# A change to a kernel

A Trainium2 kernel in raw Bass. Each change is traced through the code before it is run; then its result is given, and at the end why.

## The inputs

From the reference program:

~~~python
D_MODEL = 1024
BATCH = 1
SEQ = 256
DEPTH = 1
CHUNK = 64
Q_BLOCK = 128
N_MEM = 256
EPS = 1e-6
HG_HEADS = 4
HG_DK = 128
HG_DV = 128
HG_WIDTH = HG_HEADS * HG_DK
FOX_HEADS = 8
FOX_DH = 64
FOX_WIDTH = FOX_HEADS * FOX_DH
MEM_HEADS = 4
MEM_DH = 128
MEM_WIDTH = MEM_HEADS * MEM_DH
N_BRANCH = 3
D_FF = 2816
CONV_W = 3
IN_SPLITS = (HG_WIDTH, HG_WIDTH, HG_WIDTH, HG_WIDTH,
             FOX_WIDTH, FOX_WIDTH, FOX_WIDTH, FOX_HEADS,
             MEM_WIDTH, N_BRANCH * D_MODEL)
IN_COLS = 4 * HG_WIDTH + 3 * FOX_WIDTH + FOX_HEADS + MEM_WIDTH + N_BRANCH * D_MODEL
HEAD_DIM = 64
N_DIFF_HEADS = (D_MODEL // 2) // (2 * HEAD_DIM)
N_DIL_HEADS = (D_MODEL // 2) // HEAD_DIM
DIFF_WIDTH = N_DIFF_HEADS * 2 * HEAD_DIM
DIL_WIDTH = N_DIL_HEADS * HEAD_DIM
MIX_WIDTH = DIFF_WIDTH + DIL_WIDTH
D_FF_2 = 256 * ((8 * D_MODEL // 3 + 255) // 256)
DILATED_CONFIGS = ((128, 1), (512, 4), (2048, 16))
NUM_BUCKETS = 32
MAX_DISTANCE = 2048
_drawn_inputs = setup_inputs
def setup_inputs(seed=0):
    out = dict(first_inputs(seed))
    for name, value in second_inputs(seed + 1).items():
        if name != "x":
            out[name + "_2"] = value
    return out
def setup_inputs(seed=0):
    import zlib
    import numpy as np
    out = dict(_drawn_inputs(seed))
    spreads = {}
    factors = {'norm_mix_g': 3.459,
     'norm_mem_g': 8.0,
     'hgrn_lb_logits': 8.0,
     'hgrn_norm_g': 6.749,
     'fox_f_bias': 3.678,
     'fox_q_norm_g': 8.0,
     'fox_k_norm_g': 8.0,
     'mem_q_norm_g': 8.0,
     'mem_k_norm_g': 8.0,
     'norm_ffn_g': 11.135,
     'ffn_conv_b': 15.35,
     'ffn1_norm_2': 10.194,
     'lambda_q1_2': 200.0,
     'lambda_k2_2': 200.0,
     'ffn2_norm_2': 30.248,
     'mix_norm_2': 8.0,
     'lambda_k1_2': 64.0,
     'lambda_q2_2': 3.655,
     'subln_gain_2': 64.0,
     'rel_bias_2': 24.784}
    for name, (base, spread) in spreads.items():
        noise = np.random.default_rng([zlib.crc32(name.encode()), seed]).standard_normal(out[name].shape)
        drawn = base * np.exp(spread * noise) if base else spread * noise
        out[name] = __import__('jax').numpy.asarray(drawn.astype(out[name].dtype))
    for name, factor in factors.items():
        out[name] = (out[name] * factor).astype(out[name].dtype)
    return out
~~~

## The kernel

This version passes the check below. Parts that the changes do not touch are left out, as marked.

~~~python
import concourse.bass as bass
from concourse import mybir
from concourse.alu_op_type import AluOpType as ALU
from contextlib import ExitStack
F32 = mybir.dt.float32
F32R = mybir.dt.float32r
U8 = mybir.dt.uint8
I32 = mybir.dt.int32
ACT = mybir.ActivationFunctionType
AXX = mybir.AxisListType.X
EPS = 1e-6
ROOT = 1024 ** -0.5
# ... lines 13 to 21 left out
EIGHT = tuple(range(8))
# ... lines 23 to 31 left out
        self.banks, self.n = banks, 0
    def take(self):
        self.n += 1
        return self.banks[(self.n - 1) % len(self.banks)]
class Tiles:
    def __init__(self):
        self.at, self.full, self.free = {}, [0] * 8, [0] * 8
    def take(self, key, b, full=True):
        before = self.free[b]
        self.full[b] += full
        self.free[b] += 1
        self.at[key] = (b, self.full[b], self.free[b])
        return before
class Count:
    def __init__(self, sem):
        self.sem, self.n = sem, 0
# ... lines 48 to 100 left out
def v3(x):
    return x.rearrange("p (t n) -> p t n", t=2)
def heads(x, n):
    return x.rearrange("p (h d) -> p h d", h=n)
def build(nc, plan, I, out):
    ctx = ExitStack()
    with ctx:
        def sb(name, n, dt=F32, parts=128):
            return ctx.enter_context(nc.sbuf_tensor(name, [parts, n], dt))
        def sem(name):
            return ctx.enter_context(nc.semaphore(name))
# ... lines 112 to 115 left out
        sm, RB = sb("sm", 704), sb("RB", 256)
# ... lines 117 to 125 left out
        GT, BIGT = FP[:, 0:112], FP[:, 112:6256]
        HG = sb("HG", 5 * 1024)
        Am, Ax = sb("Am", 1024), sb("Ax", 512)
# ... lines 129 to 132 left out
        ps = ctx.enter_context(nc.psum_tensor("ps", [128, 4096], F32))
        bank = [ps[:, 512 * i:512 * i + 512] for i in range(8)]
# ... lines 135 to 139 left out
        raw_in = [sem(f"raw_in{i}") for i in range(NR)]
        first_in = [sem(f"first_in{p}") for p in range(len(PIECES))]
        w1_in = [sem(f"w1_in{p}") for p in range(2)]
        x_in, c_in, vt_in, fb_in, lam_in, masks_in, mem_in, mt_in, gain_in, bias_in, out_st = (
            sem(n) for n in ("x_in", "c_in", "vt_in", "fb_in", "lam_in", "masks_in", "mem_in", "mt_in", "gain_in",
                             "bias_in", "out_st"))
        ff_hi, ff_lo, x0_hi = sem("ff_hi"), sem("ff_lo"), sem("x0_hi")
        xt_hi, xt_lo, mt_hi, mt_lo = (sem(n) for n in ("xt_hi", "xt_lo", "mt_hi", "mt_lo"))
        w0_hi, w0_lo, w1_hi, w1_lo = (sem(n) for n in ("w0_hi", "w0_lo", "w1_hi", "w1_lo"))
        ps_full = [sem(f"ps_full{b}") for b in range(8)]
        ps_free = [sem(f"ps_free{b}") for b in range(8)]
        w_hi, w_lo, turn_hi, down_done, half_done = (sem(n) for n in ("w_hi", "w_lo", "turn_hi", "down_done", "half_done"))
# ... lines 152 to 157 stand in the diff
        lb_sub, lb_exp, steps_set = sem("lb_sub"), sem("lb_exp"), sem("steps_set")
        lam_mul, lam_sum, lam_exp, lam_made = (sem(n) for n in ("lam_mul", "lam_sum", "lam_exp", "lam_made"))
        f_made, k_made, f_ln = (sem(n) for n in ("f_made", "k_made", "f_ln"))
        dec_sub, dec_exp, dec_mul = (sem(n) for n in ("dec_sub", "dec_exp", "dec_mul"))
        ch_sub, ch_exp, ch_mul = (sem(n) for n in ("ch_sub", "ch_exp", "ch_mul"))
        ho_sq, ho_sum, ho_rs, ya_made = (sem(n) for n in ("ho_sq", "ho_sum", "ho_rs", "ya_made"))
        lg_neg, lg_abs, lg_exp, lg_one, lg_ln, lf_made = (
            sem(n) for n in ("lg_neg", "lg_abs", "lg_exp", "lg_one", "lg_ln", "lf_made"))
        fk_made, fq_made = (sem(n) for n in ("fk_made", "fq_made"))
        lf_clear = sem("lf_clear")
        mem_sq, mem_rs, gate_sig = (sem(n) for n in ("mem_sq", "mem_rs", "gate_sig"))
        h_sq, h_sum, h_made = (sem(n) for n in ("h_sq", "h_sum", "h_made"))
        guard, pv_done, comb_made, share_made = sem("guard"), sem("pv_done"), sem("comb_made"), sem("share_made")
        bias_neg, bias_made = sem("bias_neg"), sem("bias_made")
        oa_sq, oa_sum, oa_done, sub_made = (sem(n) for n in ("oa_sq", "oa_sum", "oa_done", "sub_made"))
        mrg_fox, mrg_all, m_hi = (sem(n) for n in ("mrg_fox", "mrg_all", "m_hi"))
        cross_made, up_made, act_made = (sem(n) for n in ("cross_made", "up_made", "act_made"))
        cv_in, cv_out, ff_act, ff_y, y_hi, y_lo = (sem(n) for n in ("cv_in", "cv_out", "ff_act", "ff_y", "y_hi", "y_lo"))
        fin_sq, fin_hn, fin_rs, fin_a, fin_v = (sem(n) for n in ("fin_sq", "fin_hn", "fin_rs", "fin_a", "fin_v"))
        fin_pre, fin_root = sem("fin_pre"), sem("fin_root")
# ... lines 178 to 183 left out
        Q, K, G, E0, E1 = (HG[:, 1024 * j:1024 * j + 1024] for j in range(5))
        E = (E0, E1)
        Qf, Kf = (Q, Iv[:, :]), (K, Vm[:, :])
        QA, KA = BIGT[:, 4096:5120], BIGT[:, 5120:6144]
        QB, KB = Q, K
        ROW = (slice(0, 64), slice(64, 128))
        first = BIGT[:, :].rearrange("p (k n) -> p k n", n=768)
# ... lines 191 to 219 left out
        U = {key: i for i, (key, _) in enumerate(plan)}
        NU = len(plan)
        tiles = Tiles()
        at = tiles.at
        unit_end = {}
        turn_no, first_half = {}, {}
        half_count = [0]
        def full(key):
            return ps_full[at[key][0]], at[key][1]
        def free(key):
            return ps_free[at[key][0]], at[key][2]
        def emptied(key):
            return ps_free[at[key][0]], 1
# ... lines 233 to 238 left out
        def hT_at(k):
            return hTh[:, k * 256:k * 256 + 256], hTl[:, k * 256:k * 256 + 256]
        def x_first(k):
            return first[:, k, 0:256]
        def mem_turned(k):
            return XT[:, k * 256:k * 256 + 256]
        def w_first(k):
            return first[:, k, 256:768]
# ... lines 247 to 254 left out
        def sums(key):
            t = ps[:, 512 * at[key][0]:512 * at[key][0] + 1024].rearrange("p (m s n) -> p m s n", m=2, s=2)
            return t[:, :, 0, :], t[:, :, 1, :]
        def up_no(key):
            return 22 * key[1] + 2 * key[2] + key[3]
        def up_key(n):
# ... lines 261 to 266 stand in the diff
            return yT_at(k) if k < 4 else hT_at(k - 4)
        def turned(a, i):
            return PT[i % 2] if a == 0 else PT[i // 2 % 2] if i < 8 else PT2[i % 6]
        def values_at(a, i):
            return i + 1 if a == 0 else 13 + i // 2 if i < 8 else 9 + i
# ... lines 272 to 287 left out
        def by_token(n):
            return RB[:, :].unsqueeze(1).to_broadcast([128, n, 256])
        def pe_program(pe):
            W, T = Banks(0, 1), Banks(2, 3, 4, 5)
            WF, UP = Banks(0, 1, 6, 7), Banks(0, 6)
            def take(key, b, filled=True):
                before = tiles.take(key, b, filled)
                if before:
                    pe.wait_ge(ps_free[b], before)
                return bank[b]
            def weights(i):
                pe.wait_ge(w_lo, i + 1)
            def three(o, lw, rw, ks, first, last, ready=None):
                (lh, ll), (rh, rl) = lw, rw
                for k in ks:
                    for j, (l, r) in enumerate(((lh, rh), (lh, rl), (ll, rh))):
                        if j == 0 and ready is not None and ready(k) is not None:
                            pe.wait_ge(*ready(k))
                        ins = pe.matmul(o, l(k), r(k), start=first and k == ks[0] and j == 0,
                                        stop=last and k == ks[-1] and j == 2)
                return ins
            def wide(o, lh, ks, first):
                for k in ks:
                    pe.matmul(o, lh(k), hT_both(k), start=first and k == ks[0], stop=False)
            def narrow(o, ll, ks, last):
                for k in ks:
                    ins = pe.matmul(o[:, 256:512], ll(k), hT_at(k)[0], start=False, stop=last and k == ks[-1])
                return ins
            def weight_left(i, n, o):
                s = i % NS
                return (lambda k: wh[s][:, k * n + o:k * n + o + 128], lambda k: wl[s][:, k * n + o:k * n + o + 128])
# ... lines 319 to 327 left out
            def right(src):
                return (lambda k: src(k)[0], lambda k: src(k)[1])
            def rows_out(key, banks, mid=None):
                i, b = U[key], banks.take()
                t = take(key, b)
                weights(i)
                for m in range(2):
                    ins = three(t[:, m * 256:m * 256 + 256], weight_left(i, 256, m * 128), right(hT_at),
                                EIGHT, True, True)
                    if m == 0 and mid:
# ... lines 338 to 343 stand in the diff
            def up_each(*keys):
                for key in keys:
                    b, ts = take_two(key)
                    pe.wait_ge(w_hi, U[key] + 1)
                    for m in range(2):
                        wide(ts[m], weight_left(U[key], 256, m * 128)[0], EIGHT, True)
                    weights(U[key])
                    for m in range(2):
                        ins = narrow(ts[m], weight_left(U[key], 256, m * 128)[1], EIGHT, True)
                    ins.then_inc(ps_full[b], 1)
                    unit_end[U[key]] = full(key)
            def up_both(*keys):
                bs, ts = [0, 0], [None, None]
                for j in range(2):
                    bs[j], ts[j] = take_two(keys[j])
                    pe.wait_ge(w_hi, U[keys[j]] + 1)
                    for m in range(2):
                        wide(ts[j][m], weight_left(U[keys[j]], 256, m * 128)[0], EIGHT, True)
                for j in range(2):
                    weights(U[keys[j]])
                    for m in range(2):
                        ins = narrow(ts[j][m], weight_left(U[keys[j]], 256, m * 128)[1], EIGHT, True)
                    ins.then_inc(ps_full[bs[j]], 1)
                    unit_end[U[keys[j]]] = full(keys[j])
            def toks_out(key, banks, src=hT_at, ready=None, mid=None):
# ... lines 369 to 376 left out
                ins.then_inc(ps_full[b], 1)
                unit_end[i] = full(key)
            def toks_halves(name, banks, mids):
                bs = [banks.take(), banks.take()]
                for r in range(2):
                    i = U[name, r]
                    weights(i)
                    for m in range(2):
                        t = bank[bs[m]] if r else take((name, m), bs[m])
                        ins = three(t[:, :], left(hT_at, m), weight_wide(i, r), EIGHT[4 * r:4 * r + 4], r == 0, r == 1)
                        if r:
                            ins.then_inc(ps_full[bs[m]], 1)
# ... lines 389 to 395 left out
            def turn(key, src, p, n, split=True):
# ... lines 397 to 403 left out
                ins.then_inc(ps_full[b], 1)
# ... lines 405 to 410 left out
            def spread(k):
# ... lines 412 to 419 left out
                ins.then_inc(ps_full[b], 1)
            def norm_pair(key0, key1, k):
                keys = (key0, key1)
                bs = [[WF.take(), WF.take()] for _ in range(2)]
# ... lines 424 to 430 stand in the diff
                    for j in range(2):
                        if not half:
                            ts[j] = [take(keys[j] + (m,), bs[j][m]) for m in range(2)]
                            weights(U[keys[j]])
# ... lines 435 to 443 left out
                        if half:
                            unit_end[U[keys[j]]] = full(keys[j] + (1,))
                            if j == 0:
                                spread(k)
            def up_pair(keys, k):
                bs, ts = [0, 0], [None, None]
                def highs(j, ks, first):
# ... lines 451 to 458 left out
                def lows(j, ks, last):
# ... lines 460 to 462 left out
                    if last:
                        ins.then_inc(ps_full[bs[j]], 1)
                        unit_end[U[keys[j]]] = full(keys[j])
                for j in range(2):
                    bs[j], ts[j] = take_two(keys[j])
                    pe.wait_ge(w_hi, U[keys[j]] + 1)
# ... lines 469 to 483 left out
            ts = [[take(("hg", m, c), bs[c][m]) for c in range(2)] for m in range(2)]
# ... lines 485 to 547 left out
            def hgrn_out():
                for m in range(2):
# ... lines 550 to 562 left out
                    ins.then_inc(ps_full[6 + m], 1)
# ... lines 564 to 580 left out
            pe.matmul(t[:, 128:256], diag[:, 128:256], tri, start=False, stop=True).then_inc(ps_full[b], 1)
            def score_operands(a, i, m, n):
                if a == 0 and i >= 8:
                    kb, q, k = i - 8, G, Am
                else:
                    kb, q, k = i // 2, Qf[i % 2], Kf[i % 2]
                return q[:, kb * 256 + m * 128:kb * 256 + m * 128 + 128], k[:, kb * 256:kb * 256 + n]
            def scores(a, i):
# ... lines 589 to 597 left out
                elif i % 2 == 0:
                    pe.wait_ge(*free(("ht", "mq", (i - 8) // 2)))
                    pe.wait_ge(*free(("ht", "mk", (i - 8) // 2)))
                for m in range(2):
                    x, z = cuts(a, i)[m]
                    l, r = score_operands(a, i, m, z - x)
                    ins = pe.matmul(t[:, x:z], l, r, start=True, stop=True)
                ins.then_inc(ps_full[b], 1)
# ... lines 606 to 616 stand in the diff
                    for j in range(2):
                        ins = pe.matmul(ts[j][:, x:z], q[ROW[j], c + m * 128:c + m * 128 + 128], k[ROW[j], c:c + z - x],
                                        start=True, stop=True)
                        if m == 1:
                            ins.then_inc(ps_full[bs[j]], 1)
            def turns(a, i):
                b = T.take()
                t = take(("t", a, i), b)
                if a and i < 8:
                    pe.wait_ge(comb_made, i + 1)
                    src = combined(i // 2)
                else:
                    pe.wait_ge(share_made, shares_at(a, i))
                    src = P[i % 2]
                for j, (m, kb) in enumerate(blocks(a, i)):
                    o = cuts(a, i)[m][0] + kb * 128
                    ins = pe.transpose(t[:, j * 128:j * 128 + 128], src[:, o:o + 128], ident)
                ins.then_inc(ps_full[b], 1)
# ... lines 635 to 679 left out
            def step(a, s=None, t=None, vs=()):
                if s is not None:
                    pair_scores(s) if a else scores(a, s)
                for v in vs:
                    if a == 0 and v >= 8:
                        mem_values(v)
                    elif a == 1 and v < 8:
                        values(a, v)
                    elif v % 2 == 0:
                        pair_values(a, v)
                if t is not None:
                    turns(a, t)
# ... lines 692 to 767 left out
            def second_half(k):
                ts = begin_half(k, 0)
# ... lines 770 to 777 left out
            ts = begin_half(1, 1)
# ... lines 779 to 804 left out
            def ffn(f, k, k_next):
                for j in range(11):
                    keys = ("up", f, j, 0), ("up", f, j, 1)
# ... lines 808 to 828 left out
                for n in (2, 3, 0, 1):
                    down_part(f, 10, n).then_inc(ps_full[acc[n]], 1)
# ... lines 831 to 835 left out
            def last_units(f):
# ... lines 837 to 840 left out
                unit_end[U["down", f, 8]] = (down_done, 10 * f + 9)
# ... lines 842 to 845 left out
                down_part(f, 10, 2).then_inc(ps_full[acc[2]], 1)
                down_part(f, 10, 0).then_inc(ps_full[acc[0]], 1)
                down_part(f, 9, 3)
                down_part(f, 10, 3).then_inc(ps_full[acc[3]], 1)
                down_part(f, 9, 1).then_inc(ps_full[acc[1]], 1)
                unit_end[U["down", f, 9]] = full(("acc", f, 1))
                b0 = UP.take()
                for h in range(2):
                    b = b0 + h
                    t = take(("last", h), b)
                    down_part(f, 10, 1, t, 256 * h, 256).then_inc(ps_full[b], 1)
            ffn(0, 1, 2)
# ... lines 858 to 874 stand in the diff
                for p in range(2):
                    turn(("oa", p), OA, p, 512)
                pair_scores(14)
            toks_halves("vb", W, {(0, 0): lambda: (turns(1, 10), step(1, 12)), (0, 1): lambda: step(1, None, 11),
                                  (1, 0): diff_rows, (1, 1): lambda: (turns(1, 12), turns(1, 13))})
            bs = [W.take(), W.take()]
            ts = [take(("out", 4, 1, 0), bs[0]), None]
            weights(U["wo", 4, 1, 0])
            pe.wait_ge(*free(("oa", 0)))
            pe.wait_ge(*free(("oa", 1)))
            stretch(("wo", 4, 1, 0), ts[0], 0, EIGHT[:4])
            step(1, None, 14, [8, 9, 10, 11])
            step(1, None, 15)
            ts[1] = take(("out", 4, 1, 1), bs[1])
            stretch(("wo", 4, 1, 0), ts[1], 1, EIGHT[:4])
            step(1, None, None, [12, 13, 14, 15])
            weights(U["wo", 4, 1, 1])
# ... lines 892 to 897 left out
        def act_program(act):
            seq = Count(a_seq)
            hi_next = [0]
            def hi_to(i):
                while hi_next[0] <= min(i, NU - 1):
                    j = hi_next[0]
                    hi_next[0] += 1
                    n = width(j)
                    if j >= NS:
                        act.wait_ge(*unit_end[j - NS])
                    act.wait_ge(*raw_ready(j))
                    act.activation(wh[j % NS][:, 0:n], raw[j % NR][:, 0:n], ACT.Copy).then_inc(w_hi, 1)
            def begin(key, ahead=2):
                hi_to(U[key] + ahead)
            def turn_hi_part(key, hi, p, scale=1.0):
                act.wait_ge(*full(key))
                act.activation(hi[:, p * 512:p * 512 + 512], bank[at[key][0]][:, :], ACT.Copy,
                               scale=scale).then_inc(turn_hi, 1)
            def values_hi(key, done, hi, p):
                act.wait_ge(pv_done, done)
                act.activation(hi[:, p * 512:p * 512 + 512], bank[at[key][0]][:, :], ACT.Copy).then_inc(turn_hi, 1)
            def turn_hi_gained(key, p, g):
                act.wait_ge(*full(key))
                for j in range(2):
                    c = p * 512 + j * 256
                    act.activation(hTh[:, c:c + 256], bank[at[key][0]][:, j * 256:j * 256 + 256], ACT.Copy,
                                   scale=gain_col(g, 2 * p + j)).then_inc(*((turn_hi, 1) if j else seq.next()))
            def squares(k, half, ready=()):
                for m in range(2):
# ... lines 927 to 931 left out
                    act.activation(E0[:, m * 512:m * 512 + 512], X[:, m * 1024 + half * 512:m * 1024 + half * 512 + 512],
                                   ACT.Square, scale=ROOT, accum_out=stat[k][0][:, 2 * half + m:2 * half + m + 1]).then_inc(sq_made, 1)
            def toks_scaled(dst, key, rs, n=256):
                act.wait_ge(*full(key))
                t = bank[at[key][0]]
                act.activation(dst[:, 0, :], t[:, 0:n], ACT.Copy, scale=rs[:, 0:1]).then_inc(*seq.next())
                act.activation(dst[:, 1, :], t[:, n:2 * n], ACT.Copy, scale=rs[:, 1:2]).then_inc(*emptied(key))
            def half_scaled(dst, name, m, rs):
# ... lines 940 to 945 stand in the diff
            def norm_turns(k, hold):
                act.wait_ge(*x_ready(k, 0))
                act.wait_ge(*x_ready(k, 1))
                squares(k, 0)
                act.wait_ge(*unit_end[hold])
# ... lines 951 to 954 left out
            act.activation(lams, ones[:, 0:2], ACT.Copy).then_inc(*seq.next())
            for n, ks in enumerate(PIECES):
                act.wait_ge(first_in[n], 16)
                for k in ks:
                    if k:
                        gained_hi((k,), 0, x_first, xt_hi)
                    act.activation(first_h[:, k, 0:512], w_first(k), ACT.Copy).then_inc(*first_done(k, w0_hi, w_hi))
            for p in range(2):
                c = slice(p * 1024, p * 1024 + 1024)
                act.wait_ge(w1_in[p], 16)
                act.activation(wh[2][:, c], raw[2][:, c], ACT.Copy).then_inc(*((w_hi, 1) if p else (w1_hi, 1)))
# ... lines 966 to 972 left out
            for m in range(2):
                for c in (1, 0):
                    t, x = bank[at["hg", m, c][0]], m * 512 + c * 256
                    act.wait_ge(*full(("hg", m, c)))
                    if c:
                        act.activation(ffx[:, 8 * m:8 * m + 8], t[:, 256:264], ACT.Copy,
                                       scale=rs0[:, m:m + 1]).then_inc(*seq.next())
                    act.activation(Sg[:, x:x + 256], t[:, 0:256], ACT.Copy, scale=rs0[:, m:m + 1]).then_inc(*emptied(("hg", m, c)))
# ... lines 981 to 989 left out
            for u in range(2):
                begin(("hq", u))
                act.wait_ge(*free(("hq", u)))
                act.activation(E1[:, u * 512:u * 512 + 512], Q[:, u * 512:u * 512 + 512], ACT.Sigmoid).then_inc(q_sig, 1)
# ... lines 994 to 1000 left out
            act.activation(ffa, ffa, ACT.Exp, scale=-1.0).then_inc(lg_exp, 1)
# ... lines 1002 to 1072 left out
            def fox_half(u, m):
                key, c = (("fqk", u), m), m * 512 + u * 256
                act.wait_ge(*full(key))
                for j in range(2):
                    act.activation(E[j][:, c:c + 256], bank[at[key][0]][:, 256 * j:256 * j + 256], ACT.Copy,
                                   scale=rs0[:, m:m + 1]).then_inc(*(emptied(key) if j else seq.next()))
# ... lines 1079 to 1138 left out
            act.wait_ge(*unit_end[U["mq", 1]])
# ... lines 1140 to 1158 left out
            act.wait_ge(*unit_end[U["mv", 1]])
# ... lines 1160 to 1167 left out
            def merged_hi(p):
                h = (hTh if p > 1 else yTh)[:, p % 2 * 512:p % 2 * 512 + 512]
                act.wait_ge(*full(("mg", p)))
                act.wait_ge(*unit_end[U["br", 1, 1] if p > 1 else U["br", 0, 1]])
                act.activation(h, bank[6 + p % 2][:, :], ACT.Copy).then_inc(m_hi, 1)
# ... lines 1173 to 1179 left out
            def project(k):
# ... lines 1181 to 1184 left out
                squares(k, 1)
                act.wait_ge(*unit_end[U["wo", k, 1, 0] - 1])
                for p in (2, 3):
                    turn_hi_gained(("n", k, p), p, k)
                begin(("wo", k, 0, 1))
# ... lines 1190 to 1196 stand in the diff
                act.wait_ge(pv_done, 12)
                act.dma_start(times, I["times"]).then_inc(bias_in, 16)
            def second_sums(key):
                n, (_, t) = up_no(key), sums(key)
                act.wait_ge(*full(key))
                if n >= 2:
                    act.wait_ge(*free(up_key(n - 2) + ("x",)))
                act.activation(v3(crossed_out(n)), t, ACT.Copy).then_inc(cross_made, 1)
            def ffn(f, k, yT_free, k_next):
                for j in range(11):
                    n = 11 * f + j
                    keys = (("up", f, j, 0), ("up", f, j, 1))
                    c, g = P[j % 2], PT[j % 2]
                    if j == 0:
                        hi_to(U[keys[0]] + 1)
                        norm_turns(k, U["wo", k, 0, 1] if k == 1 or k == 4 else U["up", k - 2, 10, 1])
                        hi_to(U[keys[0]] + 2)
                        second_sums(keys[0])
                        hi_to(U[keys[0]] + 3)
# ... lines 1216 to 1224 left out
                    if f == 0:
                        for m in range(2):
                            act.activation(c[:, m * 256:m * 256 + 256], g[:, m * 256:m * 256 + 256], ACT.Identity,
                                           scale=col("cw", 44 + 2 * j + m), bias=col("cb", 2 * j + m)).then_inc(cv_in, 1)
# ... lines 1229 to 1234 left out
                        if 2 <= j < 6:
                            act.wait_ge(bias_in, 32)
                            piece = BIGT[:, j * 1024 - 2048:j * 1024 - 1024]
                            act.activation(piece, piece, ACT.Copy, scale=-1.0).then_inc(bias_neg, 1)
# ... lines 1239 to 1244 left out
                    if late and j == 10:
                        hi_to(U["down", f, 10])
                    act.wait_ge(ff_y, n + 1)
                    if j >= 2:
                        act.wait_ge(*unit_end[U["down", f, j - 2]])
                    elif j == 0:
                        act.wait_ge(*unit_end[yT_free])
                    act.activation(yTh[:, j % 2 * 512:j % 2 * 512 + 512], g[:, :], ACT.Copy).then_inc(y_hi, 1)
                if k_next is not None:
                    begin(("down", f, 9))
                    hi_to(U["down", f, 10] + 2)
                    squares(k_next, 1, [free(("acc", f, 2 + m)) for m in range(2)])
                    act.wait_ge(*unit_end[U["down", f, 9] - 1])
                    for p in (2, 3):
                        turn_hi_gained(("n", k_next, p), p, k_next)
            project(1)
            toeplitz()
            ffn(0, 1, U["wo", 1, 0, 0], 2)
            ffn(1, 2, U["down", 0, 10], 3)
# ... lines 1264 to 1273 stand in the diff
            begin(("va", 1))
            half_scaled(Vt, "va", 0, rs3)
# ... lines 1276 to 1293 stand in the diff
            exps(1, 13)
            act.wait_ge(sub_made, 1)
            act.wait_ge(*unit_end[U["down", 1, 10]])
            for p in range(2):
                turn_hi_part(("oa", p), yTh, p, gs)
# ... lines 1299 to 1302 left out
            hi_to(U["wo", 4, 1, 0] + 2)
            act.wait_ge(*unit_end[U["vb", 1]])
# ... lines 1305 to 1320 left out
            def last_scaled(m, nh):
                h = Hn[:, m * 1024 + nh * 512:m * 1024 + nh * 512 + 512]
                act.activation(h, h, ACT.Copy, scale=fin[m][1]).then_inc(fin_a, 1)
# ... lines 1324 to 1339 left out
        def dve_program(dve):
            seq = Count(v_seq)
            lo_next = [0]
            def lo_to(i):
                while lo_next[0] <= min(i, NU - 1):
# ... lines 1345 to 1347 left out
                    dve.wait_ge(w_hi, j + 1)
                    dve.tensor_tensor(wl[j % NS][:, 0:n], raw[j % NR][:, 0:n], wh[j % NS][:, 0:n].bitcast(F32),
                                      ALU.subtract).then_inc(w_lo, 1)
            def lo_half(j, part):
                c = slice(part * 1024, part * 1024 + 1024)
                if part == 0:
                    dve.wait_ge(w_hi, j + 1)
# ... lines 1355 to 1360 left out
            def turn_lo_part(key, hi, lo, p, scale=None):
# ... lines 1362 to 1368 left out
                ins.then_inc(*emptied(key))
            def turn_lo_gained(key, p, g):
                dve.wait_ge(turn_hi, turn_no[key])
                for j in range(2):
                    c = slice(p * 512 + j * 256, p * 512 + j * 256 + 256)
                    dve.scalar_tensor_tensor(out=hTl[:, c], in0=bank[at[key][0]][:, j * 256:j * 256 + 256],
                                             scalar=gain_col(g, 2 * p + j), in1=hTh[:, c].bitcast(F32), op0=ALU.mult,
                                             op1=ALU.subtract).then_inc(*(emptied(key) if j else (turn_lo_half, 1)))
            def rstd_pair(s0, s1, y):
                a, t = (x[:, 0:2] for x in scratch_v)
                dve.scalar_tensor_tensor(out=a, in0=s0, scalar=EPS, in1=s1, op0=ALU.add, op1=ALU.add).then_inc(*seq.next())
                dve.wait_ge(*seq.now())
                dve.tensor_scalar(y.bitcast(I32), a.bitcast(I32), -0.5, MAGIC, ALU.mult, ALU.add).then_inc(*seq.next())
                for r in range(3):
# ... lines 1383 to 1388 left out
                    dve.scalar_tensor_tensor(out=y, in0=t, scalar=1.5, in1=y, op0=ALU.add,
# ... lines 1390 to 1398 left out
            def spread_out(k):
                dve.wait_ge(*full(("rb", k)))
                dve.tensor_copy(RB[:, :], bank[at["rb", k][0]][:, 0:256]).then_inc(*emptied(("rb", k)))
                dve.wait_ge(*free(("rb", k)))
            def norm_pair(key, k):
                lo_to(U[key] + 1)
                turn_lo_gained(("n", k, 0), 0, k)
                turn_lo_gained(("n", k, 1), 1, k)
# ... lines 1407 to 1421 stand in the diff
                for m in range(2):
                    dve.tensor_tensor(d[:, m, :], t[:, m, :], v3(crossed_out(n))[:, m, :],
                                      ALU.add).then_inc(*emptied((key, key + ("x",))[m]))
            def rows_scaled(dst, key, scale=None):
                o, i = v3(dst), v3(bank[at[key][0]][:, :])
                dve.wait_ge(*full(key))
                if scale is None:
                    ins = dve.tensor_tensor(o, i, by_token(2), ALU.mult)
                else:
                    ins = dve.scalar_tensor_tensor(out=o, in0=i, scalar=scale, in1=by_token(2), op0=ALU.mult, op1=ALU.mult)
                ins.then_inc(*emptied(key))
# ... lines 1433 to 1441 left out
            for k in EIGHT:
# ... lines 1443 to 1446 left out
                dve.wait_ge(*first_split(k, w0_hi, w_hi))
# ... lines 1448 to 1453 left out
            for p in range(2):
                c = slice(p * 1024, p * 1024 + 1024)
                dve.wait_ge(*((w_hi, 3) if p else (w1_hi, 1)))
# ... lines 1457 to 1548 left out
            def chunk_sub():
                g4, e4 = (x.rearrange("p (h c b) -> p h c b", h=4, b=64) for x in (G, E1))
                last = [g4[:, :, c, 63:64] for c in range(4)]
# ... lines 1552 to 1811 left out
            def ffn(f, k, scale, k_next):
                for j in range(11):
                    n = 11 * f + j
                    ka, kv = ("up", f, j, 0), ("up", f, j, 1)
# ... lines 1816 to 1833 left out
                    if f == 0:
                        dve.wait_ge(cv_in, 2 * j + 2)
                        for d in (1, 2):
                            if d == 2:
                                dve.wait_ge(*seq.now())
                            for m in range(2):
                                w = c[:, m * 256 + d:m * 256 + 256]
                                dve.scalar_tensor_tensor(out=w, in0=g[:, m * 256:m * 256 + 256 - d],
                                                         scalar=col("cw", 22 * (2 - d) + 2 * j + m), in1=w, op0=ALU.mult,
                                                         op1=ALU.add).then_inc(*(seq.next() if d == 1 else (cv_out, 1)))
# ... lines 1844 to 1847 left out
                    dve.tensor_tensor(v3(c), v3(c), by_token(2), ALU.mult).then_inc(act_made, 1)
# ... lines 1849 to 1872 left out
                if k_next is None:
# ... lines 1874 to 1877 left out
                x_part(f, 2, scale)
                x_part(f, 3, scale)
                lo_half(following + f, 0)
                x_part(f, 0, scale)
                turn_lo_gained(("n", k_next, 2), 2, k_next)
                turn_lo_gained(("n", k_next, 3), 3, k_next)
                x_part(f, 1, scale)
                lo_half(following + f, 1)
                lo_to(following + 1)
            project(1)
# ... lines 1888 to 1904 stand in the diff
            begin(("va", 0))
            combine(1)
            begin(("va", 1))
            guards(1, 4)
            copies(1, 3)
            guards(1, 5)
            combine(2)
            guards(1, 6)
            begin(("qb", 0))
# ... lines 1914 to 1932 stand in the diff
            guards(1, 10)
            copies(1, 8)
# ... lines 1935 to 1941 stand in the diff
            copies(1, 10)
            guards(1, 13)
            shares(1, 11)
            begin(("vb", 0))
# ... lines 1946 to 1977 left out
            def last_rstd(m, n):
# ... lines 1979 to 1981 left out
                dve.tensor_scalar(h, ss[:, m + 1:m + 2], fin_before[m], -0.5, ALU.add, ALU.mult).then_inc(*seq.next())
# ... lines 1983 to 1987 left out
                dve.tensor_scalar(y, t, 1.5, y0, ALU.add, ALU.mult).then_inc(fin_rs, 1)
# ... lines 1989 to 2155 left out
def laid_out(inputs):
    import numpy as np
    I = {name: np.asarray(a) for name, a in inputs.items()}
    c, masks, row, times, log_times = constants()
    weights = weight_plan(I)
# ... lines 2161 to 2180 left out
    first = np.concatenate([turned(I["x"][0]).reshape(128, 8, 256), units[0:2].reshape(2, 128, 4, 512).transpose(1, 0, 2, 3).reshape(128, 8, 512)], 2)
# ... lines 2182 to 2203 left out
~~~

## The check

Each version is built for the chip and then run in the instruction-level simulator with its race detector on. The run must end, and the outputs must be finite and agree with the reference within bounds. A version can fail by a data race, a semaphore race, a deadlock, NaN or inf, wrong values, a read of memory that it has not written, or a refusal by the build. The simulator fills memory that was never written with NaN and refuses most reads of bytes that still belong to an earlier tile.

## Change 1, to the kernel above

~~~diff
--- before.py
+++ after.py
@@ -152,6 +152,7 @@
         turn_lo_half = sem("turn_lo_half")
         rstd_made, diag_made, ones_set = (sem(n) for n in ("rstd_made", "diag_made", "ones_set"))
         sq_made = sem("sq_made")
+        rows_joined, rows_made = sem("rows_joined"), sem("rows_made")
         a_seq, v_seq, p_seq = sem("a_seq"), sem("v_seq"), sem("p_seq")
         f_sig, q_sig, q_made, g_sig, g_made = (sem(n) for n in ("f_sig", "q_sig", "q_made", "g_sig", "g_made"))
         am_clear, near_placed = sem("am_clear"), sem("near_placed")
@@ -261,6 +262,10 @@
             return "up", n // 22, n // 2 % 11, n % 2
         def crossed_out(n):
             return Am[:, n % 2 * 512:n % 2 * 512 + 512]
+        def rows_no(key):
+            return "ab".index(key[0][1]) * 4 + key[1] * 2 + "qk".index(key[0][0])
+        def kept(key):
+            return (Am, E1)[rows_no(key) % 2]
         def yT_at(k):
             return yTh[:, k * 256:k * 256 + 256], yTl[:, k * 256:k * 256 + 256]
         def yhT_at(k):
@@ -338,6 +343,20 @@
                         mid()
                 ins.then_inc(ps_full[b], 1)
                 unit_end[i] = full(key)
+            def crossed_rows(key, banks, mid=None):
+                i = U[key]
+                for m in range(2):
+                    b = banks.take()
+                    t = take(key + (m,), b)
+                    if m == 0:
+                        pe.wait_ge(w_hi, i + 1)
+                    wide(t, weight_left(i, 256, m * 128)[0], EIGHT, True)
+                    if m == 0:
+                        weights(i)
+                    narrow(t, weight_left(i, 256, m * 128)[1], EIGHT, True).then_inc(ps_full[b], 1)
+                    if m == 0 and mid:
+                        mid()
+                unit_end[i] = full(key + (1,))
             def take_two(key):
                 b = UP.take()
                 return b, [take(key, b), take(key + ("x",), b + 1, False)]
@@ -424,7 +443,8 @@
                 ts = [None, None]
                 def part(j, ks, first, last):
                     for m in range(2):
-                        ins = three(ts[j][m][:, 0:256], weight_left(U[keys[j]], 256, m * 128), right(hT_at), ks, first, last)
+                        wide(ts[j][m], weight_left(U[keys[j]], 256, m * 128)[0], ks, first)
+                        ins = narrow(ts[j][m], weight_left(U[keys[j]], 256, m * 128)[1], ks, last)
                         if last:
                             ins.then_inc(ps_full[bs[j][m]], 1)
                 for half, ks in enumerate((EIGHT[4:], EIGHT[:4])):
@@ -606,11 +626,8 @@
             def pair_scores(i):
                 bs = [T.take(), T.take()]
                 ts = [take(("s", 1, i + j), bs[j]) for j in range(2)]
-                if i in (0, 4):
-                    pe.wait_ge(*free(("ka", 0, 1) if i == 0 else ("ka", 1)))
-                elif i in (8, 12):
-                    pe.wait_ge(*free(("qb", i // 12)))
-                    pe.wait_ge(*free(("kb", i // 12)))
+                if i % 4 == 0:
+                    pe.wait_ge(rows_made, i // 2 + 2)
                 (q, k), c = ((QA, KA) if i < 8 else (QB, KB)), i % 8 // 2 * 256
                 for m in range(2):
                     x, z = cuts(1, i)[m]
@@ -858,17 +875,17 @@
             ffn(1, 2, 3)
             W.n, WF.n = 0, 0
             norm_pair(("qa", 0), ("ka", 0), 3)
-            rows_out(("qa", 1), W)
+            crossed_rows(("qa", 1), W)
             step(1, 0)
-            rows_out(("ka", 1), W)
+            crossed_rows(("ka", 1), W)
             step(1, 2)
             toks_halves("va", W, {(0, 0): lambda: step(1, None, 1), (1, 0): lambda: step(1, 4, 3)})
-            rows_out(("qb", 0), W, mid=lambda: step(1, 6, None, [1, 3]))
+            crossed_rows(("qb", 0), W, mid=lambda: step(1, 6, None, [1, 3]))
             step(1, None, 5)
-            rows_out(("kb", 0), W, mid=lambda: step(1, None, None, [5]))
+            crossed_rows(("kb", 0), W, mid=lambda: step(1, None, None, [5]))
             step(1, None, 7)
-            rows_out(("qb", 1), W, mid=lambda: step(1, 8, None, [7]))
-            rows_out(("kb", 1), W, mid=lambda: (turns(1, 8), step(1, 10)))
+            crossed_rows(("qb", 1), W, mid=lambda: step(1, 8, None, [7]))
+            crossed_rows(("kb", 1), W, mid=lambda: (turns(1, 8), step(1, 10)))
             step(1, None, 9)
             def diff_rows():
                 pe.wait_ge(oa_done, 1)
@@ -940,6 +957,13 @@
                 act.wait_ge(*full((name, m)))
                 act.activation(dst[:, m * 512:m * 512 + 512], bank[at[name, m][0]][:, :], ACT.Copy,
                                scale=rs[:, m:m + 1]).then_inc(*emptied((name, m)))
+            def keep_rows(key, m):
+                n = rows_no(key)
+                act.wait_ge(*full(key + (m,)))
+                if n >= 2:
+                    act.wait_ge(rows_joined, n - 1)
+                act.activation(kept(key)[:, m * 512:m * 512 + 512], bank[at[key + (m,)][0]][:, :],
+                               ACT.Copy).then_inc(*emptied(key + (m,)))
             def gained_hi(ks, g, src, made):
                 for k in ks:
                     act.activation(hTh[:, k * 256:k * 256 + 256], src(k), ACT.Copy, scale=gain_col(g, k)).then_inc(made, 1)
@@ -1190,7 +1214,7 @@
             def norm_pair(key, k):
                 hi_to(U[key] + 1)
                 norm_turns(k, U["wo", k, 0, 1] if k in (1, 4) else U["up", k - 2, 10, 1])
-                hi_to(U[key] + 3)
+                hi_to(U[key] + 2)
             def toeplitz():
                 act.wait_ge(*free(("mg", 3)))
                 act.dma_start(BIGT[:, 0:4096], I["bias"]).then_inc(bias_in, 16)
@@ -1264,10 +1288,18 @@
             rs3 = stat[3][1]
             norm_pair(("qa", 0), 3)
             act.wait_ge(rstd_made, 4)
+            for key in (("qa", 0), ("ka", 0)):
+                keep_rows(key, 0)
+                keep_rows(key, 1)
+            hi_to(U["qa", 0] + 3)
+            keep_rows(("qa", 1), 0)
             begin(("qa", 1))
+            keep_rows(("qa", 1), 1)
             exps(1, 0)
             exps(1, 1)
             begin(("ka", 1))
+            keep_rows(("ka", 1), 0)
+            keep_rows(("ka", 1), 1)
             exps(1, 2)
             exps(1, 3)
             begin(("va", 0))
@@ -1276,18 +1308,26 @@
             exps(1, 4)
             half_scaled(Vt, "va", 1, rs3)
             exps(1, 5)
+            keep_rows(("qb", 0), 0)
             begin(("qb", 0))
             exps(1, 6)
             exps(1, 7)
+            keep_rows(("qb", 0), 1)
+            keep_rows(("kb", 0), 0)
             begin(("kb", 0))
+            keep_rows(("kb", 0), 1)
+            keep_rows(("qb", 1), 0)
             begin(("qb", 1))
             exps(1, 8)
             exps(1, 9)
+            keep_rows(("qb", 1), 1)
             act.wait_ge(*free(("do", 3)))
             act.activation(E0, OA[:, :], ACT.Square).then_inc(oa_sq, 1)
+            keep_rows(("kb", 1), 0)
             begin(("kb", 1))
             exps(1, 10)
             exps(1, 11)
+            keep_rows(("kb", 1), 1)
             begin(("vb", 0))
             exps(1, 12)
             begin(("vb", 1))
@@ -1407,15 +1447,17 @@
                 norm_end(k)
                 lo_to(U[key] + 2)
                 spread_out(k)
-            def pair_scaled(dst, key, scale=None):
-                dve.wait_ge(*full(key + (1,)))
-                for m in range(2):
-                    o, i = dst[:, m * 256:m * 256 + 256], bank[at[key + (m,)][0]][:, 0:256]
-                    if scale is None:
-                        ins = dve.tensor_tensor(o, i, RB[:, :], ALU.mult)
-                    else:
-                        ins = dve.scalar_tensor_tensor(out=o, in0=i, scalar=scale, in1=RB[:, :], op0=ALU.mult, op1=ALU.mult)
-                    ins.then_inc(*emptied(key + (m,)))
+            def join_rows(dst, key, scale=None):
+                d, r = v3(dst), kept(key).rearrange("p (m s n) -> p m s n", m=2, s=2)
+                for m in range(2):
+                    dve.wait_ge(*free(key + (m,)))
+                dve.tensor_tensor(d, r[:, :, 0, :], r[:, :, 1, :], ALU.add).then_inc(rows_joined, 1)
+                dve.wait_ge(rows_joined, rows_no(key) + 1)
+                if scale is None:
+                    ins = dve.tensor_tensor(d, d, by_token(2), ALU.mult)
+                else:
+                    ins = dve.scalar_tensor_tensor(out=d, in0=d, scalar=scale, in1=by_token(2), op0=ALU.mult, op1=ALU.mult)
+                ins.then_inc(rows_made, 1)
             def up_sums(dst, key):
                 n, d, (t, _) = up_no(key), v3(dst), sums(key)
                 dve.wait_ge(cross_made, n + 1)
@@ -1888,17 +1930,17 @@
             ffn(0, 1, 1.0, 2)
             ffn(1, 2, 0.5, 3)
             norm_pair(("qa", 0), 3)
-            pair_scaled(QA[:, 0:512], ("qa", 0), -0.125)
-            pair_scaled(KA[:, 0:512], ("ka", 0))
+            join_rows(QA[:, 0:512], ("qa", 0), -0.125)
+            join_rows(KA[:, 0:512], ("ka", 0))
             dve.wait_ge(bias_made, 2)
             dve.wait_ge(lam_made, 1)
             begin(("qa", 1))
-            rows_scaled(QA[:, 512:1024], ("qa", 1), -0.125)
+            join_rows(QA[:, 512:1024], ("qa", 1), -0.125)
             guards(1, 0)
             guards(1, 1)
             begin(("ka", 1))
             combine(0)
-            rows_scaled(KA[:, 512:1024], ("ka", 1))
+            join_rows(KA[:, 512:1024], ("ka", 1))
             guards(1, 2)
             guards(1, 3)
             copies(1, 1)
@@ -1914,19 +1956,19 @@
             guards(1, 7)
             diff_out(0)
             diff_out(1)
-            rows_scaled(QB[:, 0:512], ("qb", 0), -0.125)
+            join_rows(QB[:, 0:512], ("qb", 0), -0.125)
             copies(1, 5)
             combine(3)
             diff_out(2)
             begin(("kb", 0))
-            rows_scaled(K[:, 0:512], ("kb", 0))
+            join_rows(K[:, 0:512], ("kb", 0))
             copies(1, 7)
             guards(1, 8)
             diff_out(3)
             begin(("qb", 1))
             guards(1, 9)
             shares(1, 8)
-            rows_scaled(QB[:, 512:1024], ("qb", 1), -0.125)
+            join_rows(QB[:, 512:1024], ("qb", 1), -0.125)
             dve.wait_ge(oa_sq, 1)
             dve.tensor_reduce(oass, E0.rearrange("p (a d) -> p a d", d=128), AXX, ALU.add).then_inc(oa_sum, 1)
             dve.tensor_scalar(gs, col("sub"), 1.0 - (0.8 - 0.6), None, ALU.mult).then_inc(sub_made, 1)
@@ -1935,7 +1977,7 @@
             shares(1, 9)
             guards(1, 11)
             shares(1, 10)
-            rows_scaled(K[:, 512:1024], ("kb", 1))
+            join_rows(K[:, 512:1024], ("kb", 1))
             begin(("kb", 1))
             copies(1, 9)
             guards(1, 12)
~~~

### Trace

1. The hunks, in order.
   - New semaphores `rows_joined` and `rows_made`.
   - `rows_no` numbers the eight row products; `kept` picks `Am` or `E1` by parity.
   - PE gets `crossed_rows`, one bank per `m`.
   - PE `norm_pair.part` now fills 512 columns of banks 0, 1, 6, 7.
   - `pair_scores` waits on `rows_made` instead of `ps_free`.
   - Six `rows_out` calls become `crossed_rows`.
   - ACT gets `keep_rows`, PSUM to `kept`.
   - ACT `norm_pair` ends at `hi_to(U[key] + 2)`; sixteen `keep_rows` calls follow, with `hi_to(U["qa", 0] + 3)` among them.
   - DVE `pair_scaled` becomes `join_rows`, and eight calls are replaced.

2. Numbering. `rows_no` gives qa0=0, ka0=1, qa1=2, ka1=3, qb0=4, kb0=5, qb1=6, kb1=7. DVE calls `join_rows` in exactly this order. `pair_scores` waits for `i // 2 + 2`: i=0 gives 2, i=4 gives 4, i=8 gives 6, i=12 gives 8. i=0,2 read columns 0:512 of QA/KA (rows 0,1); i=4,6 read 512:1024 (rows 2,3); the QB/KB pairs follow the same rule. Calls with i=2,6,10,14 follow on PE behind those waits. The counts match.

3. Arithmetic. Is any product lost or doubled? `wide` writes high weight times (high | low) over 512 columns; `narrow` adds low weight times high to `o[:, 256:512]`. Adding the halves gives hh + hl + lh, the same three products as `three`. In `norm_pair`, half 0 has `first` true and starts the bank once at k=4; the narrow matmuls and half 1 use `start=False`. The Trainium skill's PSUM page says that the start clears written-bits over the whole bank. One start per bank and one group per bank lose nothing. `crossed_rows` also starts each bank once.

4. Layout. `keep_rows` stores 512 columns at `m*512`. `kept(key)` is 1024 wide (`Am` 1024, `E1` 1024), and the view `(m s n)` has n=256. `r[:, :, 0, :] + r[:, :, 1, :]` is [128,2,256], matching `v3(dst)` of a 512-wide slice. The -0.125 scale and `by_token(2)` are the operands `rows_scaled` used. ACT reads PSUM in float32, and DVE's two tensor inputs are in SBUF at full partitions; both are legal.

5. Read-after-write. Does DVE read `kept` too early? It waits `free(key + (m,))` for both m, incremented by the ACT copies themselves. The second DVE operation reads `d` in place; `dve.wait_ge(rows_joined, rows_no(key) + 1)` waits for the add. That closes both.

6. Reuse of `kept`. Row n shares a buffer with n-2, and ACT waits `rows_joined >= n-1`. For n=2 that is 1, the add of row 0. For n=5 it is 4, the add of row 3. For n=7 it is 6, the add of row 5. Only DVE increments it. The scaling reads `d`, so release after the add is enough.

7. First writes. `Am` last held the crossed halves of up numbers 42 and 43, read by DVE `up_sums`, which increments `ps_free` of the UP banks. PE `take` for banks 0, 1, 6, 7 waits on those counts before the new products, and ACT waits `full`. The read is ordered before the overwrite. For `E1`, the last printed users are the first mixer's `fox_half` and `chunk_sub`; the printed squares use `E0` alone, and so does `oa_sq`. The bodies of `exps`, `combine` and `diff_out` are left out, so another use of `E1` or `Am` cannot be shown.

8. PSUM counts. Does moving the release from DVE to ACT leave two racing increments? Each new use of bank 0 or 1 waits for the former count in `take`, and the next reader waits `full`, so only one release is outstanding. `("qa",1)` now occupies banks 0,1, as do ka1, va, qb0 and onward; each has exactly one `emptied` per `take`.

9. Deadlock at the start. With `wh` slots possibly as few as three, `hi_to(U["qa",0]+3)` may wait for the end of qa0, which PE reaches without anything later on ACT. ACT drains all four banks. PE qa1 needs high unit +2, supplied by `norm_pair`'s `hi_to(U+2)`, and low unit +2, supplied by DVE's `lo_to(U[key] + 2)`. `keep_rows(("qa",1),0)` needs join 0, which needs only drained banks and the RB copy. No cycle.

10. Middle. PE row ka1 follows `pair_scores(0)`, which needs `rows_made` 2. ACT takes qa1, exps 0,1, then ka1. DVE joins qa1, guards 0,1, combines, joins ka1, guards 2. Each consumer has its producer earlier. On qb0, m=0 fills bank 0 before `mid`; ACT keeps it, runs exps 6,7, then keeps m=1. PE's mid needs scores 6 and values 1,3, none of which needs the qb0 join. `copies(1, 5)` stands after that join; PE needs it only in the kb0 mid, and by then `keep_rows(("qb",0),1)` is reachable after guard 7.

11. Is there a cycle at qb1? Its mid runs `pair_scores(8)`, needing `rows_made` 6, i.e. the kb0 join. ACT keeps kb0 m=1 before qb1 m=0, and PE finished kb0 before. Then `copies(1,7)` and guards 8,9 follow, exps 8,9 run, and ACT keeps qb1 m=1, for which `shares(1,8)` on DVE has its exps.

12. Last. kb1 m=0 goes to ACT before exps 10. The mid runs turn 8 (share 8 made before the qb1 join) and scores 10. m=1 follows, ACT keeps it after exps 11, and the DVE join comes after guards 11 and share 10. `pair_scores(12)` sits in vb's first mid and needs `rows_made` 8, the kb1 join; vb0's highs come from `begin(("qb",1))`. The low weights for vb0 come from DVE at `begin(("kb",1))` at the latest, which follows a join whose product PE already finished. No cycle.

13. Old `rows_out` keys: does a printed line still call `free(("qb", n))` or `free(("ka", 1))`? Only the removed `pair_scores` waits did, and new keys carry `(m,)`. The matmul weight-slot release uses `full(key + (1,))`, after both m parts on PE; the Trainium skill's TensorE page says matmuls complete in program order.

14. Weighing. No fault follows from the printed lines. The riskiest access is ACT overwriting `Am`/`E1`; `act.wait_ge(rows_joined, n - 1)` closes reuse, and the bank chain closes the first write to `Am`. The remaining doubt is an unprinted user of `E1`. The forecast is a pass.

Verdict before the run: it passes the check (chance of passing: 83 in 100).

### Result

The version passed the check.

## Why change 1 passed

A near version deadlocked:

~~~text
DeadlockException: Deadlock detected!
simulate(): machine quiescent with 29 timeline(s) still parked — deadlock:
  core 0 I-4258: parked on SemWait { wait: SyncWait { sync_type: semaphore, id: 141, ant_name: Some("ps_free0"), wait_mode: sem_ge_imm, wait_value: Some(41), wait_reg: None }, receive_overhead_ns: 12 }
  core 0 I-6985: parked on SemWait { wait: SyncWait { sync_type: semaphore, id: 133, ant_name: Some("ps_full0"), wait_mode: sem_ge_imm, wait_value: Some(42), wait_reg: None }, receive_overhead_ns: 4 }
[cut]
~~~

From that version to this one:

~~~diff
--- before.py
+++ after.py
@@ -153,5 +153,5 @@
         rstd_made, diag_made, ones_set = (sem(n) for n in ("rstd_made", "diag_made", "ones_set"))
         sq_made = sem("sq_made")
-        rows_kept, rows_joined, rows_made = sem("rows_kept"), sem("rows_joined"), sem("rows_made")
+        rows_joined, rows_made = sem("rows_joined"), sem("rows_made")
         a_seq, v_seq, p_seq = sem("a_seq"), sem("v_seq"), sem("p_seq")
         f_sig, q_sig, q_made, g_sig, g_made = (sem(n) for n in ("f_sig", "q_sig", "q_made", "g_sig", "g_made"))
@@ -964,5 +964,5 @@
                     act.wait_ge(rows_joined, n - 1)
                 act.activation(kept(key)[:, m * 512:m * 512 + 512], bank[at[key + (m,)][0]][:, :],
-                               ACT.Copy).then_inc(rows_kept, 1)
+                               ACT.Copy).then_inc(*emptied(key + (m,)))
             def gained_hi(ks, g, src, made):
                 for k in ks:
@@ -1450,5 +1450,6 @@
             def join_rows(dst, key, scale=None):
                 d, r = v3(dst), kept(key).rearrange("p (m s n) -> p m s n", m=2, s=2)
-                dve.wait_ge(rows_kept, 2 * rows_no(key) + 2)
+                for m in range(2):
+                    dve.wait_ge(*free(key + (m,)))
                 dve.tensor_tensor(d, r[:, :, 0, :], r[:, :, 1, :], ALU.add).then_inc(rows_joined, 1)
                 dve.wait_ge(rows_joined, rows_no(key) + 1)
~~~

The easiest break was the release of PSUM. PE cannot refill a bank until `pe.wait_ge(ps_free[b], before)` is met, and `Tiles.take` raises that count at every take. The old readers released the banks on DVE. The new reader is ACT's copy, and `.then_inc(*emptied(key + (m,)))` in `keep_rows` gives one `ps_free` increment per take. DVE waits for the same increments through `dve.wait_ge(*free(key + (m,)))`, so one increment both frees the bank and publishes the SBUF copy.

The near version incremented `rows_kept` instead and waited for `2 * rows_no(key) + 2`. That orders the copy before the join, but no printed line of the new path then frees the bank. The message fits: one instruction is parked on `ps_free0` at 41, another on `ps_full0` at 42. The first is likely PE retaking bank 0, for `("qa", 1)` with m = 0. The second is likely ACT's `keep_rows` waiting for that same fill. The message names neither engine nor tile.

`kept` is guarded separately by `act.wait_ge(rows_joined, n - 1)`, and scores by `pe.wait_ge(rows_made, i // 2 + 2)`. The deciding rule is the code's own take-and-release count.

The trace in hindsight. The forecast was right. Step 8 decided it, with "each has exactly one `emptied` per `take`"; step 5 supplies the matching DVE wait. The recounts hold: `rows_made` 2, 4, 6, 8 for i = 0, 4, 8, 12, and `rows_joined` 1, 4, 6 for n = 2, 5, 7. Step 3 rested on the left-out calls of `part`, step 7 on unprinted users of `E1` and `Am`, step 9 on a guessed slot count, and steps 9 to 12 on the unit plan and the unprinted bodies of `exps`, `guards`, `copies`, `shares` and DVE's `begin`. The pass settles these for the simulator only; a chip run is not run.

To carry over. When a PSUM tile's reader moves to another engine in a kernel that counts takes per bank, check that the new last reader increments that bank's free semaphore once per take. A new semaphore that only publishes the copied data does not release the bank.
